# A change to a kernel

A Trainium2 kernel in Tile. Each change is traced through the code before it is run; then its result is given, and at the end why.

## The inputs

From the reference program:

~~~python
D_MODEL = 2048
BATCH = 1
SEQ = 256
DEPTH = 1
DEC_BATCH = 1
DEC_SEQ = 1024
PAST_LEN = 128
N_MEM = 256
D_MIX = D_MODEL
EPS = 1e-6
SSD_WIDTH = D_MIX // 2
SSD_HEAD_DIM = 64
SSD_HEADS = SSD_WIDTH // SSD_HEAD_DIM
SSD_GROUPS = 2
SSD_STATE = 128
SSD_CHUNK = 128
D_CONV = 5
CONV_CH = SSD_WIDTH + 2 * SSD_GROUPS * SSD_STATE
DT_MIN = 1e-3
DT_MAX = 1e-1
ATT_WIDTH = D_MIX // 4
ATT_HEAD_DIM = 64
ATT_HEADS = ATT_WIDTH // ATT_HEAD_DIM
ATT_KV_HEADS = 2
WINDOW = 128
BLOCK = 128
MEM_WIDTH = D_MIX - SSD_WIDTH - ATT_WIDTH
MEM_HEADS = 4
MEM_HEAD_DIM = MEM_WIDTH // MEM_HEADS
IN_SIZES = (CONV_CH, SSD_WIDTH, 2 * SSD_HEADS,
            ATT_HEADS * ATT_HEAD_DIM, ATT_KV_HEADS * ATT_HEAD_DIM, ATT_KV_HEADS * ATT_HEAD_DIM, ATT_WIDTH,
            MEM_WIDTH, MEM_WIDTH)
D_IN = sum(IN_SIZES)
kernel_name = 'hymba_bidir_ssd_swa_mem_encoder'
_drawn_inputs = setup_inputs
def setup_inputs(seed: int = 0) -> dict:
    key = jax.random.key(seed)
    ks = jax.random.split(key, 24)
    f32 = jnp.float32
    def nrm(k, shape, scale):
        return jax.random.normal(k, shape, f32) * scale
    u = jax.random.uniform(ks[8], (DEPTH, 2, SSD_HEADS), f32)
    dt0 = jnp.exp(u * (math.log(DT_MAX) - math.log(DT_MIN)) + math.log(DT_MIN))
    return {
        'x_prompt': nrm(ks[0], (BATCH, SEQ, D_MODEL), 1.0),
        'x_sample': nrm(ks[1], (DEC_BATCH, DEC_SEQ, D_MODEL), 1.0),
        'mem_prompt': nrm(ks[2], (BATCH, N_MEM, D_MODEL), 1.0),
        'mem_sample': nrm(ks[3], (DEC_BATCH, N_MEM, D_MODEL), 1.0),
        'norm_g': 1.0 + nrm(ks[4], (DEPTH, D_MODEL), 0.02),
        'w_in': nrm(ks[5], (DEPTH, D_MODEL, D_IN), D_MODEL ** -0.5),
        'conv_w': nrm(ks[6], (DEPTH, D_CONV, CONV_CH), D_CONV ** -0.5),
        'conv_b': nrm(ks[7], (DEPTH, CONV_CH), 0.02),
        'dt_bias': dt0 + jnp.log(-jnp.expm1(-dt0)),
        'a_log': jnp.log(jax.random.uniform(ks[9], (DEPTH, 2, SSD_HEADS), f32, minval=1.0, maxval=16.0)),
        'd_skip': 1.0 + nrm(ks[10], (DEPTH, SSD_HEADS), 0.02),
        'ssd_norm_g': 1.0 + nrm(ks[11], (DEPTH, SSD_WIDTH), 0.02),
        'q_norm_g': 1.0 + nrm(ks[12], (DEPTH, ATT_HEAD_DIM), 0.02),
        'k_norm_g': 1.0 + nrm(ks[13], (DEPTH, ATT_HEAD_DIM), 0.02),
        'sink': nrm(ks[14], (DEPTH, ATT_HEADS), 0.5),
        'mem_norm_g': 1.0 + nrm(ks[15], (DEPTH, D_MODEL), 0.02),
        'w_mem_kv': nrm(ks[16], (DEPTH, D_MODEL, 2 * MEM_WIDTH), D_MODEL ** -0.5),
        'mq_norm_g': 1.0 + nrm(ks[17], (DEPTH, MEM_HEAD_DIM), 0.02),
        'mk_norm_g': 1.0 + nrm(ks[18], (DEPTH, MEM_HEAD_DIM), 0.02),
        'w_out': nrm(ks[19], (DEPTH, D_MIX, D_MODEL), D_MIX ** -0.5),
    }
def setup_inputs(seed=0):
    import zlib
    import numpy as np
    out = dict(_drawn_inputs(seed))
    spreads = {}
    factors = {'norm_g': 3.399,
     'conv_b': 2.924,
     'd_skip': 8.0,
     'ssd_norm_g': 4.785,
     'q_norm_g': 8.0,
     'k_norm_g': 8.0,
     'sink': 8.0,
     'mem_norm_g': 8.0,
     'mq_norm_g': 8.0,
     'mk_norm_g': 8.0}
    for name, (base, spread) in spreads.items():
        noise = np.random.default_rng([zlib.crc32(name.encode()), seed]).standard_normal(out[name].shape)
        drawn = base * np.exp(spread * noise) if base else spread * noise
        out[name] = __import__('jax').numpy.asarray(drawn.astype(out[name].dtype))
    for name, factor in factors.items():
        out[name] = (out[name] * factor).astype(out[name].dtype)
    return out
~~~

## The kernel

This version passes the check below. Parts that the changes do not touch are left out, as marked.

~~~python
import math
from collections import deque
from contextlib import ExitStack
import concourse.bass as bass
import concourse.tile as tile
from concourse import mybir
from concourse.masks import make_identity
from concourse._compat import with_exitstack
F32 = mybir.dt.float32
F32R = mybir.dt.float32r
BF16 = mybir.dt.bfloat16
I32 = mybir.dt.int32
# ... lines 13 to 16 left out
P = 128
# ... lines 18 to 25 left out
CH, WB, RB, WA, WBB = 4, 3, 4, 5, 4
RBB = 4
RATES = ({'kv': (4.0, 1.0), 'z1': (2.2, 1.7)},
         {'kv': (1.5, 1.5), 'x': (2.1, 2.15), 'q': (2.25, 2.5), 'za': (2.15, 2.5), 'z0': (2.1, 2.5),
# ... lines 30 to 42 left out
):
    nc = tc.nc
    V, A, G, T, S = nc.vector, nc.scalar, nc.gpsimd, nc.tensor, nc.sync
# ... lines 46 to 54 left out
    ev = ctx.enter_context(tc.tile_pool(name="ev", bufs=2))
    sm = ctx.enter_context(tc.tile_pool(name="sm", bufs=2))
# ... lines 57 to 61 left out
    def const(shape, name, dtype=F32):
        return cp.tile(shape, dtype, tag=name, name=name)
    def lconst(shape, name, dtype=F32):
        return cl.tile(shape, dtype, tag=name, name=name)
    def psum(name):
        return mix.tile([P, 512], F32, tag="mix", name=name)
    identr = const([P, P], "identr", F32R)
    ident = identr.bitcast(F32)
# ... lines 70 to 76 left out
    V.tensor_copy(identr, whole)
    rx = const([P, 14], "rx")
    carry = const([P, 12, 4], "carry")
    def dram(shape, name):
        return dr.tile(shape, F32, tag=name, name=name)
# ... lines 82 to 97 left out
    def rsqrt(dst, src, scale, n):
        G.tensor_scalar(out=dst, in0=src, scalar1=scale, scalar2=EPS, op0=ALU.mult, op1=ALU.add)
        G.tensor_tensor(out=dst, in0=dst, in1=mhalf[:, :n], op=ALU.pow)
# ... lines 101 to 107 left out
    def queue(lane, fn, ts):
        for t in ts:
            lanes[lane].append(((fn.__name__, t), fn(t)))
    marks = []
    def step(lane):
        name, gen = lane[0]
        try:
            with ExitStack() as st:
                for ins in marks:
                    st.enter_context(tc.issue_after(ins))
# ... lines 118 to 135 left out
    rbc = {}
# ... lines 137 to 142 left out
    def fill_direct(q, j, src, gain=None, n=640, norm=False):
# ... lines 144 to 149 left out
        if norm:
            V.scalar_tensor_tensor(out=ch, in0=ch, scalar=gain, in1=rbc[1], op0=ALU.mult, op1=ALU.mult)
# ... lines 152 to 155 left out
        else:
            A.activation(h, ch, AF.Copy, scale=gain)
            V.scalar_tensor_tensor(out=l, in0=ch, scalar=gain, in1=h.bitcast(F32), op0=ALU.mult, op1=ALU.subtract)
        yield
    def wsplit(raw, h, l):
        a = A.activation(h, raw, AF.Copy)
        b = V.tensor_sub(l, raw, h.bitcast(F32))
        marks[:] = a.ins, b.ins
# ... lines 164 to 210 left out
    def block_feat(name, evac):
# ... lines 212 to 214 left out
        for kk in range(KT // 2):
# ... lines 216 to 225 left out
            for kks in ([(kk - 1, kk)] if tail else [(kk,)]):
                for f in range(2):
                    for k in [2 * x + j for x in kks for j in range(2)]:
                        q, m = divmod(k, 4)
                        sh, sl = [x[:, k % 2, f * P:(f + 1) * P] for x in hls[k // 2]]
                        for half in range(2):
                            c = slice(half * 320, half * 320 + 320)
# ... lines 233 to 243 left out
    def ev_gate(c, base):
        def f(i, ps):
            z = ev.tile([P, 512], F32, tag="evt" if i % 2 else "evu", name="zs")
            A.activation(z, ps, AF.Tanh, scale=0.5)
            V.scalar_tensor_tensor(out=z, in0=z, scalar=1.0, in1=ps, op0=ALU.add, op1=ALU.mult)
            S.dma_start(z_d[c][base + i], z)
        return f
    def ev_gateT(c, grp, f0):
        def f(fc, ps):
            z = ev.tile([P, 640], F32, tag="evu", name="zs")
            for b in range(2):
                zb, p = z[:, b * 320:b * 320 + 320], ps[b][:, :320]
                A.activation(zb, p, AF.Tanh, scale=0.5)
                V.scalar_tensor_tensor(out=zb, in0=zb, scalar=1.0, in1=p, op0=ALU.add, op1=ALU.mult)
# ... lines 258 to 275 left out
    def some_left():
        with ExitStack() as st:
            for ins in marks:
                st.enter_context(tc.issue_after(ins))
            left.popleft()()
    def conv_work(grp, fc, u):
# ... lines 282 to 284 left out
        def first_tap():
            c.append(ev.tile([P, 650], F32, tag="evt", name="c")[:, :n])
            A.activation(c[0], u[:, :n], AF.Identity, scale=cw[0], bias=vec[:, R_CB + fc:R_CB + fc + 1])
        def tap(k):
            if grp == 0 and k == 2:
                V.tensor_copy(carry[:, fc, :], u[:, 638:642])
            V.scalar_tensor_tensor(out=c[0], in0=u[:, k:k + n], scalar=cw[k], in1=c[0], op0=ALU.mult, op1=ALU.add)
        def silu():
            A.activation(u[:, :n], c[0], AF.Tanh)
        def last():
            V.scalar_tensor_tensor(out=u[:, :n], in0=u[:, :n], scalar=1.0, in1=c[0], op0=ALU.add, op1=ALU.mult)
# ... lines 296 to 308 left out
    def ev_conv(grp, f0):
        us = []
        def f(fc, ps):
# ... lines 312 to 319 left out
            us.append(u)
# ... lines 321 to 333 left out
    def w2(name):
        return mp.tile([P, 512], F32, tag="wa", name=name, bufs=WA)
# ... lines 336 to 343 left out
    def mk_prep(i):
# ... lines 345 to 352 left out
        V.reduce_sum(out=ss, in_=hv(sq, 4), axis=AX.X)
# ... lines 354 to 357 left out
        V.scalar_tensor_tensor(out=hv(kr, 4), in0=hv(kr, 4), scalar=rm, in1=hb(r, 4, P), op0=ALU.mult, op1=ALU.mult)
# ... lines 359 to 363 left out
        for h in range(4):
            T.transpose(ps[:, h * P:(h + 1) * P], kr[:, h * P:(h + 1) * P], ident)
        c = slice((i % 2) * P, (i % 2) * P + P)
# ... lines 367 to 374 left out
    def mem_values(b):
# ... lines 376 to 378 left out
        for a in range(2):
            V.tensor_scalar(out=mv[:, a, :], in0=mv[:, a, :], scalar1=rx[:, 10 + 2 * b + a:11 + 2 * b + a],
                            scalar2=None, op0=ALU.mult)
# ... lines 382 to 399 left out
    def mq_fetch(t):
        qr = mp.tile([P, 512], F32R, tag="wa", name="mq", bufs=WA)
# ... lines 402 to 407 left out
    def taken(name, t):
        return fetched.pop((name, t)) if (name, t) in fetched else fetch[name](t)
# ... lines 410 to 413 left out
    def k_prep(t):
# ... lines 415 to 419 left out
        V.reduce_sum(out=ss, in_=hv(sq, 2), axis=AX.X)
        rr = sm.tile([P, 2], F32, tag="s2", name="krr", bufs=4)
        rsqrt(rr, ss, 1.0 / 64, 2)
        yield
        r3 = hv(r, 2)
        V.tensor_mul(r3, r3, hb(rr, 2, 64))
        V.tensor_mul(r3, r3, gq.unsqueeze(1).broadcast_to([P, 2, 64]))
        kh = mp.tile([P, 4, 2, 64], F32R, tag="wa", name="kh", bufs=WA)
# ... lines 428 to 430 left out
            V.tensor_sub(kh[:, 2:4, d, :], r3, kh[:, 0:2, 0, :].bitcast(F32))
        yield
        yield
        ps = psum("pk")
        kf = kh.rearrange("p a b d -> p (a b d)")
        for a in range(4):
            T.transpose(ps[:, a * P:(a + 1) * P].bitcast(F32R), kf[:, a * P:(a + 1) * P], identr)
        sl = t if t < 5 else t - 3
        c = slice(sl * P, (sl + 1) * P)
        V.tensor_copy(kT[:, :, c], hv(ps[:, :256], 2))
        A.activation(kL[:, :, c], hv(ps[:, 256:], 2), AF.Copy)
        fetch_next()
        yield
    def kv_shift():
        V.tensor_copy(kT[:, :, 0:2 * P], kT[:, :, 3 * P:5 * P].bitcast(F32))
        V.tensor_copy(kL[:, :, 0:2 * P], kL[:, :, 3 * P:5 * P].bitcast(F32))
        V.tensor_copy(v_all[:, 0:2, :], v_all[:, 3:5, :])
    def dt_prep(t0):
        grp = t0 // 5
        ts = slice(t0, t0 + 5)
        flat = lambda a: a[:, ts, :].rearrange("p t h -> p (t h)")
        t6 = (t0 + 1) % 6
        wj, dd = [a[:, t6:t6 + 5, :].rearrange("p t h -> p (t h)") for a in (wj_all, dd_all)]
        t5 = lambda a: a.rearrange("p (t h) -> p t h", t=5)
        x = flat(dt_all)
        e, s = [mp.tile([P, 512], F32, tag="xs", name=n, bufs=2)[:, :160] for n in "es"]
        w, l = [mp.tile([P, 512], F32, tag="ya", name=n, bufs=2)[:, :160] for n in "wl"]
        V.scalar_tensor_tensor(out=e, in0=x, scalar=-1.0, in1=x, op0=ALU.mult, op1=ALU.min)
        A.activation(e, e, AF.Exp)
        V.tensor_scalar(out=s, in0=e, scalar1=2.0, scalar2=None, op0=ALU.add)
        V.reciprocal(out=s, in_=s)
        V.tensor_mul(s, s, e)
        V.tensor_mul(w, s, s)
        V.tensor_scalar(out=e, in0=w, scalar1=1.0 / 17, scalar2=None, op0=ALU.mult)
        for c in (15, 13, 11, 9, 7, 5, 3):
            V.scalar_tensor_tensor(out=e, in0=e, scalar=1.0 / c, in1=w, op0=ALU.add, op1=ALU.mult)
        V.scalar_tensor_tensor(out=e, in0=e, scalar=1.0, in1=s, op0=ALU.add, op1=ALU.mult)
        V.tensor_scalar(out=e, in0=e, scalar1=2.0, scalar2=None, op0=ALU.mult)
        V.scalar_tensor_tensor(out=x, in0=x, scalar=0.0, in1=e, op0=ALU.max, op1=ALU.add)
        yield
        da = e
        V.tensor_mul(t5(da), dt_all[:, ts, :], aneg.unsqueeze(1).broadcast_to([P, 5, 32]))
        yield
        V.tensor_scalar(out=w, in0=x, scalar1=1e-30, scalar2=None, op0=ALU.max)
        V.tensor_scalar(out=l, in0=w.bitcast(I32), scalar1=math.log(2.0) / 2 ** 23, scalar2=-126.957 * math.log(2.0),
                        op0=ALU.mult, op1=ALU.add)
        yield
        yield
        lower = w2("lower")[:, :P]
        G.affine_select(out=lower, in_=ones, compare_op=ALU.is_ge, fill=0.0, base=0,
                        pattern=[[-1, P]], channel_multiplier=1)
        yield
        yield
        ps = psum("pacs")
        p5 = t5(ps[:, :160])
        T.matmul(p5[:, :, 0:16], upper, t5(da)[:, :, 0:16], start=True, stop=True)
        T.matmul(p5[:, :, 16:32], lower, t5(da)[:, :, 16:32], start=True, stop=True)
        T.matmul(ps[:, 160:320], ones, da, start=True, stop=True)
        ac = wb("ac", shape=(P, 512))
        A.activation(ac[:, :320], ps[:, :320], AF.Copy)
        for _ in range(2):
            A.activation(s, l, AF.Exp)
            d = da
            V.tensor_sub(d, w, s)
            V.tensor_add(s, w, s)
            V.reciprocal(out=s, in_=s)
            V.tensor_mul(d, d, s)
            V.scalar_tensor_tensor(out=l, in0=d, scalar=2.0, in1=l, op0=ALU.mult, op1=ALU.add)
        A.activation(flat(eacs_all), ac[:, 0:160], AF.Exp)
        A.activation(flat(cd_all), ac[:, 160:320], AF.Exp)
        V.tensor_sub(wj, l, ac[:, 0:160])
        V.tensor_add(dd, wj, ac[:, 160:320])
        A.activation(dd, dd, AF.Exp)
        yield
        ps = psum("pact")
        T.transpose(ps[:, :P], ac[:, 0:128], ident)
        T.transpose(ps[:32, P:2 * P], ac[:, 128:160], ident)
        acT = wb("acT", shape=(P, 512))
        A.activation(acT[:, :P], ps[:, :P], AF.Copy)
        A.activation(acT[:32, P:2 * P], ps[:32, P:2 * P], AF.Copy)
# ... lines 511 to 516 stand in the diff
        na = k1 - k0
        nk = na * P
        d0 = (k0 - (t - 1)) * P
        s0 = k0 if t < 4 else k0 - 3
        grp, ti = divmod(t, 5)
        tc_ = slice(ti * P, (ti + 1) * P)
        q = taken("attn", t)
        yield
        sq = w2("sq")
        A.activation(sq, q, AF.Square)
        ss = sm.tile([P, 8], F32, tag="s8", name="qss", bufs=4)
        V.reduce_sum(out=ss, in_=hv(sq), axis=AX.X)
        r = sm.tile([P, 8], F32, tag="s8", name="qr", bufs=4)
        rsqrt(r, ss, 1.0 / 64, 8)
        G.tensor_tensor(out=r, in0=r, in1=steep, op=ALU.mult)
        for _ in range(3):
            yield
        q3 = hv(q)
        V.tensor_mul(q3, q3, hb(r, 8, 64))
        yield
        qT = []
        for b in range(2):
            qh = mp.tile([P, 4, 2, 64], F32R, tag="wa", name="qh", bufs=WA)
            qb = q3[:, 4 * b:4 * b + 4, :]
            A.activation(qh[:, :, 0, :], qb, AF.Copy)
            V.tensor_sub(qh[:, :, 1, :], qb, qh[:, :, 0, :].bitcast(F32))
            yield
            ps = psum("pq")
            qf = qh.rearrange("p a b d -> p (a b d)")
            for a in range(4):
                T.transpose(ps[:, a * P:(a + 1) * P].bitcast(F32R), qf[:, a * P:(a + 1) * P], identr)
            o = mp.tile([P, 512], F32R, tag="qT", name="qT", bufs=2)
            A.activation(o, ps, AF.Copy)
            qT.append(o)
        z = w2("za")
        S.dma_start(hv(z, 4), zT_d[0][grp][:, :, tc_])
        yield
# ... lines 554 to 560 stand in the diff
                h = 4 * kv + rr
                ps = psum("psc")
                st = qT[kv][:, rr * P:(rr + 1) * P]
                T.matmul(ps[:, :nk], st, kT[:, kv, s0 * P:s0 * P + nk], start=True, stop=False)
                T.matmul(ps[:, :nk], st, kL[:, kv, s0 * P:s0 * P + nk], start=False, stop=True)
                V.tensor_tensor_reduce(out=lg[:, kv, :nk], in0=pdist[:, d0:d0 + nk], in1=ps[:, :nk], scale=2.0 ** -(h + 1),
                                       scalar=nsink[:, h:h + 1], op0=ALU.add, op1=ALU.min, accum_out=nm[:, kv:kv + 1])
            den = sm.tile([P, 2], F32, tag="m2", name="den", bufs=10)
            for kv in range(2):
                A.activation(lg[:, kv, :nk + 1], lg[:, kv, :nk + 1], AF.Exp, scale=-1.0, bias=nm[:, kv:kv + 1],
                             accum_out=den[:, kv:kv + 1])
            V.reciprocal(out=den, in_=den)
# ... lines 573 to 588 stand in the diff
            pT = state_.pop("pT")
            po = psum("po")
            for a in range(na):
                for kv in range(2):
                    T.matmul(hv(po[kv * 64:kv * 64 + 64, :2 * P], 2), v_all[:, s0 + a, kv * 64:kv * 64 + 64],
                             pT[:, kv, :, a * P:(a + 1) * P], start=(a == 0), stop=(a == na - 1))
            c = slice(half * 2 * P, (half + 1) * 2 * P)
            V.tensor_mul(oT[:, c], po[:, :2 * P], z[:, c])
        scores(0)
        yield
        scores(1)
        yield
        yield
        turn_(0)
        yield
        scores(2)
        yield
        turn_(1)
        yield
        scores(3)
        yield
        values(0)
        yield
        turn_(2)
        yield
        turn_(3)
        yield
        fetch_next()
        yield
        values(1)
        yield
        S.dma_start(oT_d[0][grp][:, :, tc_], hv(oT, 4))
    def mem_attn(t):
        grp, ti = divmod(t, 5)
        tc_ = slice(ti * P, (ti + 1) * P)
        qr = taken("mem_attn", t)
        q = qr.bitcast(F32)
        yield
        def turned():
            ps = psum("pmq")
            for h in range(4):
                T.transpose(ps[:, h * P:(h + 1) * P].bitcast(F32R), qr[:, h * P:(h + 1) * P], identr)
            return ps
        tok_ = turned() if grp == 0 else q
        sq = w2("sq")
        A.activation(sq, tok_, AF.Square)
        ss = sm.tile([P, 4], F32, tag="s4", name="mss", bufs=4)
        V.reduce_sum(out=ss, in_=hv(sq, 4), axis=AX.X)
        r = sm.tile([P, 4], F32, tag="s4", name="mr", bufs=4)
        rsqrt(r, ss, 1.0 / P, 4)
        yield
        feat_ = q if grp == 0 else turned()
        qh = mp.tile([P, 512], F32R, tag="qT", name="mqh", bufs=2)
        A.activation(qh, feat_, AF.Copy)
        ql = mp.tile([P, 512], F32R, tag="qT", name="mql", bufs=2)
        V.tensor_sub(ql, feat_, qh.bitcast(F32))
        z = w2("zm")
        S.dma_start(hv(z, 4), zT_d[1][grp][:, :, tc_])
        yield
        yield
        st_ = {}
        def scores(hp):
            ps = psum("pms")
            for j in range(2):
                h = 2 * hp + j
                c = slice(h * P, (h + 1) * P)
                o = ps[:, j * 256:(j + 1) * 256]
                T.matmul(o, qh[:, c], mkH[:, h, :], start=True, stop=False)
                T.matmul(o, qh[:, c], mkL[:, h, :], start=False, stop=False)
                T.matmul(o, ql[:, c], mkH[:, h, :], start=False, stop=True)
# ... lines 659 to 665 stand in the diff
                             scale=r[:, 2 * hp + j:2 * hp + j + 1], bias=m[:, j:j + 1], accum_out=den[:, j:j + 1])
            V.reciprocal(out=den, in_=den)
            for j in range(2):
# ... lines 669 to 680 stand in the diff
            A.activation(pT, pt, AF.Copy)
            st_[hp] = pT
        oT = w2("moT")
        def values(hp):
            pT = st_.pop(hp)
            po = psum("pmo")
            for j in range(2):
                h = 2 * hp + j
                for a in range(2):
                    T.matmul(po[:, j * P:(j + 1) * P], mv[:, a, h * P:(h + 1) * P],
                             pT[:, (2 * j + a) * P:(2 * j + a + 1) * P], start=(a == 0), stop=(a == 1))
            c = slice(hp * 256, (hp + 1) * 256)
            V.tensor_mul(oT[:, c], po[:, :256], z[:, c])
        scores(0)
        yield
        scores(1)
        yield
        yield
        yield
        turn_(0)
        yield
        turn_(1)
        yield
        values(0)
        fetch_next()
        yield
        values(1)
        S.dma_start(oT_d[1][grp][:, :, tc_], hv(oT, 4))
        yield
    def wb(name, dtype=F32, shape=(P, 512)):
        return mp.tile(list(shape), dtype, tag="wb", name=name, bufs=WBB)
    def ssd_up(t):
        first = t in (0, NS)
        last = t in (NS - 1, NT - 1)
        tok = slice(t * P, (t + 1) * P)
        bcr = mp.tile([P, 4, P], F32R, tag="bc", name="bc", bufs=1)
        bc = bcr.bitcast(F32)
        S.dma_start(bc, xbc_d[8:12, :, tok].rearrange("f p c -> p f c"))
        xc = []
        for g in range(2):
            x = wb("xc", F32R, shape=(P, 4, P))
            S.dma_start(x.bitcast(F32), xbc_d[4 * g:4 * g + 4, :, tok].rearrange("f p c -> p f c"))
            xc.append(x)
        for _ in range(6 if t == 0 else 8 if t == 4 else 3):
            yield
        ps = psum("pcb")
        for g in range(2):
            T.matmul(ps[:, g * P:(g + 1) * P], bc[:, g, :], bc[:, 2 + g, :], start=True, stop=True)
            T.transpose(ps[:, 256 + g * P:256 + (g + 1) * P].bitcast(F32R), bcr[:, g, :], identr)
        bth = mp.tile([P, 2, P], F32R, tag="btok", name="bth", bufs=1)
        btl = mp.tile([P, 2, P], F32R, tag="btl", name="btl", bufs=1)
        V.tensor_copy(bth, hv(ps[:, 256:512], 2))
        V.tensor_sub(btl, hv(ps[:, 256:512], 2), bth.bitcast(F32))
        cb = mp.tile([P, 2, P], F32, tag="cb", name="cb", bufs=1)
        A.activation(cb, hv(ps[:, :256], 2), AF.Copy)
        yield
        if t < 2:
            yield
        cd2 = wb("cd2", shape=(P, 2, P))
        V.tensor_mul(cd2, cb, ident.unsqueeze(1).broadcast_to([P, 2, P]))
        cbd = sm.tile([P, 2], F32, tag="s2", name="cbd", bufs=4)
        V.reduce_sum(out=cbd, in_=cd2, axis=AX.X)
        dco = sm.tile([P, 16], F32, tag="dco", name="dco", bufs=2)
        for g in range(2):
            c = slice(8 * g, 8 * g + 8)
            V.scalar_tensor_tensor(out=dco[:, c], in0=dt_all[:, t, 16 + 8 * g:24 + 8 * g], scalar=cbd[:, g:g + 1],
                                   in1=dskip[:, c], op0=ALU.mult, op1=ALU.add)
        mts = {}
        rows_ = {}
        def rows(q):
            rf = mp.tile([P, 512], F32, tag="rf", name="rf", bufs=2)
            mt = mp.tile([P, 512], F32, tag="rb", name="rb", bufs=RBB)
            r0 = 32 * (t % 5) + 4 * q
            for d, r in enumerate((rf, mt)):
                S.dma_start(r, ac_d[t // 5][r0 + 16 * d:r0 + 16 * d + 4, :]
                            .rearrange("h c -> (h c)").partition_broadcast(P))
            rows_[q] = rf, mt
        xsT = []
        for g in range(2):
            ps = psum("pxs")
            for j in range(4):
                T.transpose(ps[:, j * P:(j + 1) * P].bitcast(F32R), xc[g][:, j, :], identr)
            xt = mp.tile([P, 512], F32, tag="xs", name="xs", bufs=2)
            V.tensor_copy(xt, ps)
            xsT.append(xt)
# ... lines 766 to 771 left out
        for g in range(2):
            c = slice(g * 512, (g + 1) * 512)
            a = mp.tile([P, 512], F32, tag="ya", name="ya", bufs=2)
            ya.append(a)
# ... lines 776 to 816 left out
        def expo(q):
            for d, r in enumerate(rows_[q]):
                for j in range(4):
                    c = slice(j * P, (j + 1) * P)
# ... lines 821 to 826 left out
        def weights(q):
            mt = rows_.pop(q)[1]
# ... lines 829 to 883 left out
    def norm_ssd():
        if "y" in last_y:
            t, ys, rs = last_y.pop("y")
            for g in range(2):
                V.tensor_scalar(out=ys[g], in0=ys[g], scalar1=rs[:, g:g + 1], scalar2=None, op0=ALU.mult)
                last_y[g] = t, ys[g]
    def turn_ssd(g):
        if g in last_y:
            t, y = last_y.pop(g)
            ps = psum("pr")
            for j in range(4):
                T.transpose(ps[:, j * P:(j + 1) * P], y[:, j * P:(j + 1) * P], ident)
            o = mp.tile([P, 512], F32, tag="rb", name="so", bufs=RBB)
            A.activation(o, ps, AF.Copy)
            S.dma_start(oT_d[2 + g][t // 5][:, :, t % 5 * P:(t % 5 + 1) * P], hv(o, 4))
    def ssd_down(t):
        first = t in (0, NS)
        last = t in (NS - 1, NT - 1)
        tok = slice(t * P, (t + 1) * P)
        ss = sm.tile([P, 2], F32, tag="s2", name="yss", bufs=4)
        if not last:
            cc = mp.tile([P, 2, P], F32, tag="btok", name="cc", bufs=1)
            S.dma_start(cc, xbc_d[10:12, :, tok].rearrange("f p c -> p f c"))
        ld = []
        for g in range(2):
            c = slice(g * 512, (g + 1) * 512)
            y = mp.tile([P, 512], F32, tag="ya" if t % 2 else "rf", name="yd", bufs=2)
            S.dma_start(y, yp_d[t][:, c])
            if g == 0 and t < 5:
                z = mp.tile([P, 512], F32R, tag="xs", name="zd", bufs=2)
                S.dma_start(hv(z.bitcast(F32), 4), yT_d[:, :, tok])
            else:
                z = mp.tile([P, 512], F32, tag="xs", name="zd", bufs=2)
# ... lines 917 to 921 left out
            d = mp.tile([P, 4, P], F32R, tag="rb", name="ydT", bufs=RBB)
            S.dma_start(d.bitcast(F32), yd_d[t][:, 4 * g:4 * g + 4, :])
            ld.append((y, z, st, d))
        def diag_in(g):
            ps = psum("pd")
            for j in range(4):
                T.transpose(ps[:, j * P:(j + 1) * P].bitcast(F32R), ld[g][3][:, j, :], identr)
# ... lines 929 to 934 left out
        for g in range(2):
            c = slice(g * 512, (g + 1) * 512)
            y, z, st, _ = ld[g]
            if g == 0 and t < 5:
                zr, z = z, psum("pz")
                for j in range(4):
                    T.transpose(z[:, j * P:(j + 1) * P].bitcast(F32R), zr[:, j * P:(j + 1) * P], identr)
# ... lines 942 to 961 left out
        G.tensor_scalar(out=rs, in0=rs, scalar1=0.5, scalar2=None, op0=ALU.mult)
# ... lines 963 to 992 left out
    def seven_rows(k):
# ... lines 994 to 997 left out
        a, b = raw.pop(k)
        in_two(k, slice(0, 1), hv(a, 2)[:, 0:1])
        in_two(k, slice(5, 7), hv(b, 2))
    def seven_split(k, i):
        in_two(k, slice(1 + 2 * i, 3 + 2 * i), sums[k][i])
    plan = {}
    for k in range(8):
        at = 2 * k - 5 if k < 4 else 4 * k - 13 if k < 7 else 13
        end = 16 if k == 7 else at
        for j, f, args in ((at - 2, seven_load, ()), (at, seven_sums, ()), (end, seven_rows, ()),
                           (end + 1, seven_split, (0,)), (end + 2, seven_split, (1,))):
            plan.setdefault(j, []).append((f, k) + args)
    def beside_step(j):
        with ExitStack() as st:
            for ins in marks:
                st.enter_context(tc.issue_after(ins))
            for f, *args in sorted(plan.get(j, ()), key=lambda x: (x[0] is seven_load, x[1])):
                f(*args)
    def ev_pair(u):
        r0, r1 = [ev.tile([P, 2, 320], F32, tag=n, name="yr") for n in ("evt", "evu")]
        w = rp.tile([P, 2, 320], F32, tag="ch", name="yu", bufs=CH)
        rows_ = [slice(c, c + P) for c in (u * P, D // 2 + u * P)]
# ... lines 1020 to 1046 left out
    def weight_sums(src, i):
        if i >= 8 * src.shape[0]:
# ... lines 1049 to 1056 left out
        with tc.high_priority(offset=HP[2]):
# ... lines 1058 to 1060 left out
            for o, x, y, op in ((s1, w21, w22, ALU.add), (w21, w11, w21, ALU.subtract),
                                (s2, s1, w11, ALU.subtract), (s4, w12, s2, ALU.subtract)):
                G.tensor_tensor(out=o, in0=x, in1=y, op=op)
        ahead.append((raw, sums))
    def block_pair(src, u, rows_of, begin, lead=1):
# ... lines 1066 to 1068 left out
        for k in range(8):
            weight_sums(src, 8 * u + k + lead)
            with tc.high_priority(offset=HP[2]):
                raw, sums = ahead.pop(0)
# ... lines 1073 to 1076 left out
                with ExitStack() as st:
                    if u == 0 and k > 1 and src is w_in_pairs:
                        for ins in last_split:
                            st.enter_context(tc.issue_after(ins))
# ... lines 1081 to 1112 left out
    def p_fill(k):
        for i, x in enumerate(raw[k]):
# ... lines 1115 to 1118 left out
            V.scalar_tensor_tensor(out=x, in0=x, scalar=vec[:, g_:g_ + 1], in1=rbc[0], op0=ALU.mult, op1=ALU.mult)
# ... lines 1120 to 1127 left out
    def p_split(k):
        tt[k] = h, l = [fin.tile([P, 4, 320], F32R, tag=f"{n}{k}", name=n) for n in ("tH", "tL")]
        for i, x in enumerate(raw.pop(k)):
            c = slice(2 * i, 2 * i + 2)
# ... lines 1132 to 1134 left out
    for k in range(8):
        at = (9, 12, 15, 17, 20, 22, 25, 27)[k]
        sums_at = (at + 1, 32, 34)[max(0, k - 5)]
        for j, f in ((at - 2, p_load), (at, p_fill), (sums_at, p_sums), (sums_at + 1, p_split)):
            p_plan.setdefault(j, []).append((f, k))
    def p_step(j):
        if j == 9:
            need(x_rows, [0])
        with ExitStack() as st:
            for ins in marks:
                st.enter_context(tc.issue_after(ins))
# ... lines 1146 to 1169 left out
                elif p == 5:
                    V.tensor_add(w[:, 1], ps, w[:, 0])
                elif p == 3:
                    V.tensor_add(r0[:, 1], ps, w[:, 1])
                elif p == 7:
                    V.tensor_tensor(out=r1, in0=ps.unsqueeze(1).broadcast_to([P, 2, 320]), in1=w, op=ALU.add)
                else:
                    V.tensor_add(r1[:, 0], ps, r1[:, 0])
                    left.extend(work(kind, f0, tiles))
            return f
        return begin
    def conv_left(_, f0, us):
        return conv_two(*[conv_work(0, f0 + i, us[i]) for i in range(2)])
    def turned_left(dst, f0, rs):
        def store():
            for i in range(2):
                S.dma_start(dst[:, f0 + i, :], rs[i][:, :640])
        return [store]
    def gate_left(dst, f0, rs):
        th = []
        def tanhs():
            for r in rs:
                th.append(ev.tile([P, 640], F32, tag="evt", name="th"))
                A.activation(th[-1], r[:, :640], AF.Tanh, scale=0.5)
        def last(i):
            V.scalar_tensor_tensor(out=th[i], in0=th[i], scalar=1.0, in1=rs[i][:, :640], op0=ALU.add, op1=ALU.mult)
            S.dma_start(dst[:, f0 + i, :], th[i])
        return [tanhs, lambda: last(0), lambda: last(1)]
    def stats(tiles, place, ahead=4, group=None):
        n = 4 * len(tiles)
        group = group or n
        pieces, s4 = {}, None
        for g in range(0, n, group):
            m = min(group, n - g)
            for i in range(m + ahead):
                if i >= ahead:
                    t, c = divmod(g + i - ahead, 4)
                    if c == 0:
                        s4 = sm.tile([P, 4], F32, tag="s4", name="xs4", bufs=4)
                    x = pieces.pop(g + i - ahead)
                    A.activation(x, x, AF.Square, accum_out=s4[:, c:c + 1])
                    if c == 3:
                        r = rx[:, tiles[t][1]:tiles[t][1] + 1]
                        V.reduce_sum(out=r, in_=s4, axis=AX.X)
                        rsqrt(r, r, 1.0 / D, 1)
                if i < m:
                    t, c = divmod(g + i, 4)
                    pieces[g + i] = place(i)
                    with tc.issue_after(last_load[0].ins):
                        S.dma_start(pieces[g + i], tiles[t][0][:, c * 512:c * 512 + 512])
                yield
    def x_stats(_):
        yield from stats([(xrow(t), t) for t in range(5)],
                         lambda i: fin.tile([P, 512], F32, tag=f"t{'HL'[i % 2]}{7 - i // 2 % 6}", name="xst"), ahead=8)
    def stage_stats():
        yield from stats([(mrow(i), 10 + i) for i in range(4)] + [(xrow(t), t) for t in range(5, 10)],
                         lambda i: fin.tile([P, 512], F32, tag="xst", name="sst"), ahead=1, group=3)
    def run(gen, rates, after=None, hold=0, lag=2, extra=None):
        for k in gen:
            if after is not None:
                pend.extend(after(k))
            if hold:
                for _ in range(2 if k < KT - 4 else 0):
                    if pend:
                        u = pend.popleft()()
                        next(u)
                        next(u)
            else:
                if loaded and (len(loaded) == lag or not pend or k >= KT - 4):
                    next(loaded.popleft())
                if pend and k < KT - 4:
                    loaded.append(pend.popleft()())
                    next(loaded[-1])
            if k >= hold:
                pump(rates)
            if extra is not None:
                extra(k)
    def part(fn, *a, **kw):
        return lambda: fn(*a, **kw)
    def x_rows(grp):
# ... lines 1250 to 1256 stand in the diff
                t = 5 * grp + o + i
                T.matmul(ps[:, i * P:(i + 1) * P], rx[:, t:t + 1].broadcast_to([P, P]), ident, start=True, stop=True)
            V.tensor_copy(rbc[grp][:, o * P:(o + n) * P], ps[:, :n * P])
        yield
    def refill_x(grp):
        def f(k):
            q, last = divmod(k, 4)
            if last != 3:
                return []
            need(x_rows, [grp])
            return [part(fill_direct, q, j, x_turned[grp, (4 * q + j) * P:(4 * q + j + 1) * P, :],
                         gain=vec[:, R_G + 4 * q + j:R_G + 4 * q + j + 1], norm=True) for j in range(4)]
        return f
    def refill_o(grp, when):
        def f(k):
            if k not in when:
                return []
            q = when[k]
            need((attn, mem_attn, ssd_down, ssd_down)[q], range(grp * 5, grp * 5 + 5))
            return [part(fill_direct, q, j, oT_d[q][grp][:, j, :],
                         gain=None if q < 2 else vec[:, R_SG + 4 * (q - 2) + j:R_SG + 4 * (q - 2) + j + 1])
                    for j in range(4)]
        return f
    def refill_mem(q):
        return [part(fill_direct, (0, 2, 1, 3)[q], j, mem_turned[(4 * q + j) * P:(4 * q + j + 1) * P, :],
                     gain=vec[:, R_MG + 4 * q + j:R_MG + 4 * q + j + 1], n=512) for j in range(4)]
    def distances(_):
        disti = mp.tile([P, 512], I32, tag="wa", name="disti", bufs=WA)[:, :384]
        dist = w2("dist")[:, :384]
        G.iota(disti, pattern=[[-1, 384]], base=128, channel_multiplier=1)
        yield
        yield
        V.tensor_copy(dist, disti)
        V.scalar_tensor_tensor(out=dist, in0=dist, scalar=-1.0, in1=dist, op0=ALU.mult, op1=ALU.max)
        G.affine_select(out=dist, in_=dist, compare_op=ALU.is_ge, fill=FAR, base=0,
                        pattern=[[1, 384]], channel_multiplier=-1)
        G.affine_select(out=dist, in_=dist, compare_op=ALU.is_ge, fill=FAR, base=256,
                        pattern=[[-1, 384]], channel_multiplier=1)
        yield
        yield
        V.tensor_copy(pdist, dist)
        yield
    def vectors(_):
        gk, gmk = w2("gk")[:, :64], w2("gmk")[:, :P]
        for t, a in ((dtb, dt_bias.rearrange("o a h -> (o a h)")), (gm, mq_norm_g[0]), (gmk, mk_norm_g[0]),
                     (gq, q_norm_g[0]), (gk, k_norm_g[0]), (aneg, a_log.rearrange("o a h -> (o a h)")),
                     (dskip, d_skip[0]), (nsink, sink[0])):
            S.dma_start(t, a.partition_broadcast(P))
            yield
        for _ in range(4):
            yield
        V.scalar_tensor_tensor(out=gq, in0=gq, scalar=64 ** -0.5, in1=gk, op0=ALU.mult, op1=ALU.mult)
        V.scalar_tensor_tensor(out=gm, in0=gm, scalar=P ** -0.5, in1=gmk, op0=ALU.mult, op1=ALU.mult)
        yield
        V.tensor_scalar(out=nsink, in0=nsink, scalar1=-1.0, scalar2=None, op0=ALU.mult)
        for h in range(8):
            G.memset(steep[:, h:h + 1], -2.0 ** (h + 1))
        A.activation(aneg, aneg, AF.Exp)
        V.tensor_scalar(out=aneg, in0=aneg, scalar1=-1.0, scalar2=None, op0=ALU.mult)
        yield
    vec = const([P, R_N], "vec")
    A.dma_start(vec, vecs)
    warm = sm.tile([P, 1], F32, tag="warm", name="warm", bufs=1)
    A.activation(warm, one, AF.Exp)
    zero = ev.tile([P, 256], F32, tag="evt", name="zero")
    V.memset(zero, 0.0)
    for _ in range(5):
        T.matmul(psum("warm")[:, :256], zero[:, :P], zero, start=True, stop=True)
    first = refill_mem(0)
    for _ in first[0]():
        pass
    w_mk = w_mem_rows(0)
    pend.extend(first[1:] + [u for q in range(1, 4) for u in refill_mem(q)])
    queue(0, x_stats, [0])
    queue(0, x_rows, [0])
    run(block_tok(w_mk, 4, ev_mk, places=TURNED), MR[0], hold=8)
    V.tensor_scalar(out=vec[:, R_CB:], in0=vec[:, R_CB:], scalar1=0.5, scalar2=None, op0=ALU.mult)
    run(block_tok(w_mem_rows(1), 4, ev_mv, places=TURNED), MR[1], extra=p_step)
    def tok(name, w, evac, after=None, grp=0):
        run(block_tok(w, 5, evac), RATES[grp][name], after)
    def feat(name, b, evac, grp, after=None, extra=None):
# ... lines 1338 to 1357 left out
    mp = beside.enter_context(tc.tile_pool(name="mp", bufs=2))
    upper = lconst([P, P], "upper")
    G.affine_select(out=upper, in_=ones, compare_op=ALU.is_ge, fill=0.0, base=0,
# ... lines 1361 to 1382 left out
    w_kv = w_in_rows("kv")
    run(block_tok(w_kv, 5, ev_dtkv(0), before_last=lambda _: need(vectors, [0])), RATES[0]["kv"], hold=5,
# ... lines 1385 to 1388 left out
    def when_done(n, then):
        told = []
        def f(k):
# ... lines 1392 to 1394 left out
            if not left and not told:
                told.append(then())
# ... lines 1397 to 1405 left out
    def gate(name, c, after=None):
# ... lines 1407 to 1410 left out
    run(block_tok(w_kv, 5, ev_dtkv(5)), RATES[1]["kv"], extra=lambda k: some_left() if left else None)
# ... lines 1412 to 1448 left out
def _blocks():
    import numpy as np
    r = np.arange
    out = [("kv", np.r_[C_DT:C_DT + 32, C_K:C_K + 256], True)]
# ... lines 1453 to 1466 left out
def kernel(**inputs):
# ... lines 1468 to 1493 left out
    for name in _INS:
        a = _np.ascontiguousarray(inputs[name])
        arrays[f"in_{name}_dram"] = a
        args.append(nc.dram_tensor(f"in_{name}_dram", a.shape, _mybir.dt.from_np(a.dtype), kind="ExternalInput").ap())
    for i, (shape, dtype) in enumerate(_OUTS):
        dt = _mybir.dt.from_np(_np.dtype(dtype))
        args.append(nc.dram_tensor(f"out_{i}_dram", shape, dt, kind="ExternalOutput").ap())
# ... lines 1501 to 1505 left out
~~~

## The check

Each version is built for the chip and then run in the instruction-level simulator with its race detector on. The run must end, and the outputs must be finite and agree with the reference within bounds. A version can fail by a data race, a semaphore race, a deadlock, NaN or inf, wrong values, a read of memory that it has not written, or a refusal by the build. The simulator fills memory that was never written with NaN and refuses most reads of bytes that still belong to an earlier tile. Tile gives a tile its slot at its first write; tiles of one tag take their slots in the order in which the code first writes them, while other ready work may be reordered; a deadlock over slots is found when the kernel is built.

## Change 1, to the kernel above

~~~diff
--- before.py
+++ after.py
@@ -511,6 +511,15 @@
         S.dma_start(ac_d[grp][0:P, :], acT[:, :P])
         S.dma_start(ac_d[grp][P:160, :], acT[:32, P:2 * P])
         yield
+    place = [0]
+    def score_tile(name, shape):
+        place[0] ^= 1
+        tag = f"lg{place[0]}"
+        return tag, mp.tile([P] + shape, F32, tag=tag, name=name, bufs=1)
+    def as_words(tag, name, shape):
+        w = mp.tile([P] + shape, F32R, tag=tag, name=name, bufs=1)
+        G.memset(w.bitcast(F32)[(slice(None),) + tuple(slice(n - 1, n) for n in shape)], 0.0)
+        return w
     def attn(t):
         lo, hi = (0, NS) if t < NS else (NS, NT)
         k0, k1 = max(lo, t - 1), min(hi, t + 2)
@@ -554,7 +563,7 @@
         ns8 = nsink.rearrange("p (v r) -> p r v", v=2)
         state_ = {}
         def scores(rr):
-            lg = mp.tile([P, 2, 385], F32, tag="lg", name="lg", bufs=2)
+            tag, lg = score_tile("lg", [2, 385])
             G.tensor_copy(lg[:, :, nk:nk + 1], ns8[:, rr, :].unsqueeze(2))
             nm = sm.tile([P, 2], F32, tag="m2", name="nm", bufs=10)
             for kv in range(2):
@@ -573,16 +582,16 @@
             for kv in range(2):
                 V.tensor_scalar(out=lg[:, kv, :nk], in0=lg[:, kv, :nk], scalar1=den[:, kv:kv + 1], scalar2=0.5,
                                 op0=ALU.mult, op1=ALU.mult)
-            state_[rr] = lg
+            state_[rr] = tag
         def turn_(rr):
-            lg = state_.pop(rr)
+            lg = as_words(state_.pop(rr), "lgw", [2, 385])
             if rr % 2 == 0:
                 state_["pT"] = mp.tile([P, 2, 2, 384], F32, tag="pT", name="pT", bufs=1)
             pT = state_["pT"]
             for kv in range(2):
                 pt = psum("ppt")
                 for a in range(na):
-                    T.transpose(pt[:, a * P:(a + 1) * P], lg[:, kv, a * P:(a + 1) * P], ident)
+                    T.transpose(pt[:, a * P:(a + 1) * P].bitcast(F32R), lg[:, kv, a * P:(a + 1) * P], identr)
                 A.activation(pT[:, kv, rr % 2, :nk], pt[:, :nk], AF.Copy)
         oT = w2("oT")
         def values(half):
@@ -659,7 +668,7 @@
             m = sm.tile([P, 2], F32, tag="m2", name="mm", bufs=10)
             V.reduce_max(out=m, in_=hv(ps, 2), axis=AX.X)
             V.scalar_tensor_tensor(out=m, in0=m, scalar=-1.0, in1=r[:, 2 * hp:2 * hp + 2], op0=ALU.mult, op1=ALU.mult)
-            pr = mp.tile([P, 512], F32, tag="lg", name="mpr", bufs=2)
+            tag, pr = score_tile("mpr", [512])
             den = sm.tile([P, 2], F32, tag="m2", name="mden", bufs=10)
             for j in range(2):
                 A.activation(pr[:, j * 256:(j + 1) * 256], ps[:, j * 256:(j + 1) * 256], AF.Exp,
@@ -669,12 +678,12 @@
                 c = slice(j * 256, (j + 1) * 256)
                 V.tensor_scalar(out=pr[:, c], in0=pr[:, c], scalar1=den[:, j:j + 1], scalar2=0.5,
                                 op0=ALU.mult, op1=ALU.mult)
-            st_[hp] = pr
+            st_[hp] = tag
         def turn_(hp):
-            pr = st_[hp]
+            pr = as_words(st_[hp], "mprw", [513])
             pt = psum("pmt")
             for a in range(4):
-                T.transpose(pt[:, a * P:(a + 1) * P], pr[:, a * P:(a + 1) * P], ident)
+                T.transpose(pt[:, a * P:(a + 1) * P].bitcast(F32R), pr[:, a * P:(a + 1) * P], identr)
             if hp == 0:
                 st_["pT"] = mp.tile([P, 2, 768], F32, tag="pT", name="mpT", bufs=1)
             pT = st_["pT"][:, hp, :512]
@@ -1250,7 +1259,7 @@
         yield
         yield
         rbc[grp] = fin.tile([P, 640], F32, tag="rbc", name="rbc") if grp == 0 else \
-            mp.tile([P, 640], F32, tag="lg", name="rbc", bufs=2)
+            mp.tile([P, 640], F32, tag="lg0", name="rbc", bufs=1)
         for o, n in ((0, 4), (4, 1)):
             ps = psum("prx")
             for i in range(n):
~~~

### Trace

1. The hunks.
- Hunk 1 adds `score_tile`, which alternates tags `lg0` and `lg1` in pool `mp` with `bufs=1`. It also adds `as_words`, which makes a new F32R tile on a given tag and memsets its last element on GpSimd.
- Hunk 2: in `attn.scores`, `lg` [P,2,385] comes from `score_tile` instead of tag `lg`, `bufs=2`.
- Hunk 3: `state_[rr]` keeps the tag. `attn.turn_` builds `lgw` [P,2,385] F32R and transposes it with `identr` into the F32R view of `pt`.
- Hunk 4: in `mem_attn.scores`, `pr` [P,512] comes from `score_tile`.
- Hunk 5: `st_[hp]` keeps the tag. `mem_attn.turn_` builds `mprw` [P,513] F32R and transposes it into `pt`.
- Hunk 6: `rbc[1]` moves from tag `lg`, `bufs=2`, to tag `lg0`, `bufs=1`.

2. Tag sequence in one `attn(t)`. `place` starts at 0 and is flipped before use. With no other caller in between, the order of the code gives:
- `scores(0)`: `lg` on `lg1`.
- `scores(1)`: `lg` on `lg0`.
- `turn_(0)`: `lgw` on `lg1`.
- `scores(2)`: `lg` on `lg1`.
- `turn_(1)`: `lgw` on `lg0`.
- `scores(3)`: `lg` on `lg0`.
- `turn_(2)`: `lgw` on `lg1`, then `turn_(3)`: `lgw` on `lg0`.
Each tag has one slot, so `lgw` lands on the same bytes as the `lg` before it.

3. Can the one-slot tags deadlock within this sequence? Since `state_[rr] = tag` drops the handle, the last access to `lg` is the `V.tensor_scalar(out=lg[:, kv, :nk], ...)` inside `scores`. The tile is free after that write. `lgw` takes the slot at its memset and is free after its transposes. On `lg1` the chain is lg(0), lgw(0), lg(2), lgw(2). Every access of each tile is written in the code before the first write of the next tile, so the slot waits point backwards. `mem_attn` has the same form: mpr(0), mpr(1) on opposite tags, then mprw(0), mprw(1). No tile is held across a `yield`, because `scores` and `turn_` contain none. Interleaving of `attn` with `mem_attn` therefore cannot close a cycle among these tiles. It could put a foreign tile between `lg` and `lgw`, and the lane assignment that decides this is left out.

4. Who writes `lgw` under its own name? The only write is the memset. For shape [2,385] the index is `[:, 1:2, 384:385]`: one 4-byte word per partition, at element 385+384 = 769, byte 3076. Nothing else in `turn_` writes `lgw`. The Exp and the scaling all write the older tile `lg`.

5. What do the transposes read? `lg[:, kv, a * P:(a + 1) * P]`, where `lg` now names `lgw`.
- t = 0: `lo` = 0 and k0 = 0. k1 = min(hi, t + 2) = 2, so na = 2, nk = 256. The reads for kv = 0 are columns 0:128 and 128:256, bytes 0 to 1023. For kv = 1 they are elements 385 to 640.
- A middle tile, t = 5: k0 = 4, k1 = 7, na = 3. The reads cover columns 0:384 for each kv.
- The last tile, t = 9: k0 = 8, k1 = 10, na = 2.
The highest column read is 383 and the written column is 384. No byte that is read was written through `lgw`. The first transpose, kv = 0 and a = 0, reads 512 bytes per partition last written through tile `lg` of `scores(0)`. Those bytes still belong to an earlier tile, and the simulator refuses such a read. This holds whichever tile used the slot before.

6. Does ordering change that finding? The memset waits for the release of `lg`, which follows the last VectorE write. Whether the transposes are tied to the memset is less plain, since they touch different columns of the tile. They still need the slot of `lgw`, which is given at the memset, after the release of `lg`. The memset evidently exists to claim the slot. If the transposes carry no semaphore back to the VectorE writes of `lg`, a race report could come at the same instruction. The ownership fault is there on every schedule, while the race depends on waits that the builder emits.

7. `mem_attn.turn_`. The memset index is `[:, 512:513]`, byte 2048. The transposes for a = 0 to 3 read columns 0:512, bytes 0 to 2047, which is the whole of the earlier `mpr`. Again the written word lies outside the range read, so the first transpose meets the same refusal. Whichever of `attn(0)` and `mem_attn(0)` turns first fails in this way.

8. Legality of the new operands. The memset runs on GpSimd on an SBUF tile through an F32 view; the Trainium skill, "GPSIMD Engine Reference", lists memset among its operations and bars only PSUM. Byte offsets 3076 and 2048 are multiples of 4, which meets the element alignment rule. The transposes write PSUM with a 4-byte dtype. Their widths are at most 384 and 512 columns of a [P,512] tile, inside one 2 KiB bank. The input, `identr` and the output view are all F32R, so the transpose writes its input dtype. Whether the build demands a rounding producer for an F32R operand, the Trainium skill does not say. A small chance of refusal remains.

9. Space. The old tag held two slots sized by [2,385] fp32, 3080 bytes each. The new tags hold one slot each, and the largest member is still 3080 bytes, against 2052 for `mprw` and 2560 for `rbc`. The total is two slots of 3080 bytes before and after.

10. `rbc[1]` on `lg0`. It is written in `x_rows(1)` and read by `fill_direct` with `in1=rbc[1]` over sixteen fills, so it holds the only `lg0` slot across many steps. If a `scores` call on `lg0` is traced while `rbc[1]` still has readers to come, its first write waits for those readers. A cycle needs those readers to wait in turn on the attention work. Previously `attn` kept two `lg` tiles live at once (`scores(0)` and `scores(1)` before `turn_(0)`) on a two-slot tag, so an overlap with a live `rbc[1]` already meant waiting for a slot, that of `rbc[1]` or that of the other `lg`. That suggests the overlap either does not occur or resolves. The lines that place `x_rows(1)` against `attn` are left out, so no deadlock is shown.

11. Weighing. A build failure would come first in time, but neither the F32R question of step 8 nor the `lg0` hold of step 10 is shown by the printed lines. The read in steps 5 and 7 is certain: the transposes read, under a new tile, bytes written only through the previous tile of the slot. It ranks above the possible race of step 6. The forecast is that the build succeeds and the simulator stops at the first `turn_` transpose on a read of another tile's data.

Verdict before the run: it reads memory that it has not written, or goes out of bounds (chance of passing: 4 in 100).

### Result

The version failed with a data race.

~~~text
RaceCondition: Single-core race (core 0)
READ(lgw_8505) without proper synchronization with prior op WRITE(lg_8389) which is DVE instruction #889, but this READ is only synchronized with DVE instructions through #887.
Prior Instruction I-8404 : DVE TensorScalarPtr wait:S[DVE_49]>=878 out=[dt.float32@lg_8389_set:[[770, 128], [1, 384]]] in=[dt.float32@lg_8389_set:[[770, 128], [1, 384]], dt.float32@den_8400_set:[[2, 128], [1, 1]], 0.5] op0=AluOpType.mult reverse0=False op1=AluOpType.mult reverse1=False apply_transpose=False is_tensor_scalar_addr=False is_scalar_tensor_tensor=False is_tensor_tensor_scan=False negate_second_output=False 
Current Instruction I-8509 :  PE Matmult wait:S[DVE_49]>=877 out=[dt.float32r@ppt_8508_set:[[512, 128], [1, 128]]] in=[dt.float32r@identr_84_set:[[128, 128], [1, 128]], dt.float32r@lgw_8505_set:[[770, 128], [1, 128]]] start_tensor_calc=True stop_tensor_calc=True is_transpose=True tile_size=(128, 128) tile_position=(0, 0) 
~~~

## Trying a fix

The PE transpose I-8509 reads `lgw_8505` after a wait for DVE 877, which covers DVE through #887; the scaling I-8404 that writes `lg_8389` is #889. The access `[1, 384]` puts it in a tile with na = 3. `as_words` in the change makes a new tile over the old bytes, and its memset writes only word 384 of kv = 1, byte 3076. Slot release orders that memset after the scaling, but no transpose touches the word, so none waits for the memset. Step 6 raised this only as a possibility. A repair has to make PE wait for the memset ahead of every transpose while keeping the fp32 bits. A one-column matmul that reads the word and writes into the transpose's own columns does both. `mprw` has the same slip at word 512.

~~~diff
--- before.py
+++ after.py
@@ -521,4 +521,6 @@
         G.memset(w.bitcast(F32)[(slice(None),) + tuple(slice(n - 1, n) for n in shape)], 0.0)
         return w
+    def after_word(pt, a, word):
+        T.matmul(pt[:, a * P:a * P + 1], word.broadcast_to([P, P]), word, start=True, stop=True)
     def attn(t):
         lo, hi = (0, NS) if t < NS else (NS, NT)
@@ -592,4 +594,5 @@
                 pt = psum("ppt")
                 for a in range(na):
+                    after_word(pt, a, lg.bitcast(F32)[:, 1, 384:385])
                     T.transpose(pt[:, a * P:(a + 1) * P].bitcast(F32R), lg[:, kv, a * P:(a + 1) * P], identr)
                 A.activation(pT[:, kv, rr % 2, :nk], pt[:, :nk], AF.Copy)
@@ -684,4 +687,5 @@
             pt = psum("pmt")
             for a in range(4):
+                after_word(pt, a, pr.bitcast(F32)[:, 512:513])
                 T.transpose(pt[:, a * P:(a + 1) * P].bitcast(F32R), pr[:, a * P:(a + 1) * P], identr)
             if hp == 0:
~~~

Each transpose overwrites a column that its small matmul wrote, so it stays behind it on PE; the matmul waits for the memset, which waits for the release of `lg` or `mpr`. The product is zero and is overwritten. No tile or slot is added. Risks are a check that does not follow the chain from DVE through GpSimd to PE, a refusal of bytes never written as `lgw`, and a foreign tile between scores and turn through left-out lane code. Chance of passing: 66 in 100.

The patched version passed the check.

The run bears out the chain from VectorE through the GpSimd memset to TensorE in the simulator; on a chip it was not run. The patch cures the fault: each small matmul must wait, and its transpose follows on the same engine. Waiting for the memset is one way and not the only one: what a repair has to give is that each transpose waits for the scaling, directly or through another instruction. It costs one more matmul per transpose, and kv = 0 can no longer turn while kv = 1 is being scaled. The `mprw` hunk was not tested alone. Whether a foreign tile can come between scores and turn rests on left-out lines; the pass speaks against it for this order of the lanes, and the patch does not guard against it.

## Why change 1 failed

The deciding rule is in the message: a read has to be synchronized with the earlier write of the same bytes, whatever name the tile has. Before the change the scaling and the transposes named one tile `lg`, and that shared name gave the dependency.

A chip is exposed too (not run). The Trainium skill, "Trainium Architecture — The Big Picture", says that engines synchronize only through semaphores, so TensorE could transpose unscaled scores.

The trace in hindsight. Step 5 stated as certain: "Those bytes still belong to an earlier tile, and the simulator refuses such a read." It assumed that the simulator refuses every such read, where the description of the check says most. The patched version still makes these reads of `lgw` and `mprw` behind the same one-word memset and passes, so the refusal, repeated in steps 6 ("on every schedule") and 7, does not arise.

Step 6 named the race but left it open, and leaned on "They still need the slot of `lgw`, which is given at the memset". Needing a slot is not a semaphore wait. The printed code showed the gap: `state_[rr] = tag` drops the writer's tile, the memset touches column 384, the reads stop at 383, and no printed line ties these reads to the scaling. Step 11 then ranked the faults the wrong way round.

Step 7 also placed the failure at whichever of `attn(0)` and `mem_attn(0)` turns first. At t = 0 step 5 gives nk = 256, but the reported write spans 384 columns, so na = 3 and the reported tile is not t = 0.

To carry over. When a change reads a slot through a new tile of the same tag whose only own write misses the bytes read, look for a synchronizing path from the instruction that wrote those bytes under the old name to each reader, direct or through the small write that claims the slot. Without such a path, expect a data race, since claiming the slot did not by itself order the readers here.
